# A change to a kernel

A Trainium2 kernel in Tile. Each change is traced through the code before it is run; then its result is given, and at the end why.

## The inputs

From the reference program:

~~~python
D_MODEL = 1024
BATCH = 1
SEQ = 256
DEPTH = 2
EPS = 1e-6
HEAD_DIM = 64
ATTN_Q_HEADS = 8
ATTN_KV_HEADS = 2
ATTN_GROUP = ATTN_Q_HEADS // ATTN_KV_HEADS
ATTN_WIDTH = ATTN_Q_HEADS * HEAD_DIM
KV_WIDTH = ATTN_KV_HEADS * HEAD_DIM
WINDOW = 128
ATTN_BLOCK = WINDOW
ROPE_THETA = 10000.0
SSM_HEADS = 8
SSM_HEAD_DIM = 64
SSM_WIDTH = SSM_HEADS * SSM_HEAD_DIM
SSM_GROUPS = 2
SSM_HEADS_PER_GROUP = SSM_HEADS // SSM_GROUPS
SSM_STATE = 128
CONV_WIDTH = 4
CONV_CH = SSM_WIDTH + 2 * SSM_GROUPS * SSM_STATE
CHUNK = 128
MIX_WIDTH = ATTN_WIDTH + SSM_WIDTH
IN_WIDTH = ATTN_WIDTH + 2 * KV_WIDTH + SSM_WIDTH + CONV_CH + SSM_HEADS
IN_SPLITS = [ATTN_WIDTH,
             ATTN_WIDTH + KV_WIDTH,
             ATTN_WIDTH + 2 * KV_WIDTH,
             ATTN_WIDTH + 2 * KV_WIDTH + SSM_WIDTH,
             ATTN_WIDTH + 2 * KV_WIDTH + SSM_WIDTH + CONV_CH]
FFN_DIM = 2816
N_EXPERTS = 8
TOP_K = 2
EXPERT_DIM = 3584
MOE_BLOCK = 256
N_DENSE = (DEPTH + 1) // 2
~~~

The reference program's inputs, by name, type and shape:

~~~text
x: float32 [1, 256, 1024]
c: float32 [1, 1024]
positions: int32 [1, 256]
ada_w: float32 [2, 1024, 6144]
ada_b: float32 [2, 6144]
norm_mix_g: float32 [2, 1024]
norm_ffn_g: float32 [2, 1024]
w_in: float32 [2, 1024, 2312]
w_out: float32 [2, 1024, 1024]
attn_sinks: float32 [2, 8]
conv_w: float32 [2, 4, 1024]
conv_b: float32 [2, 1024]
dt_bias: float32 [2, 8]
a_log: float32 [2, 8]
d_skip: float32 [2, 8]
ssm_norm_g: float32 [2, 512]
ffn_w_gate: float32 [1, 1024, 2816]
ffn_w_up: float32 [1, 1024, 2816]
ffn_w_down: float32 [1, 2816, 1024]
router_w: float32 [1, 1024, 8]
moe_w_gate: float32 [1, 8, 1024, 3584]
moe_w_up: float32 [1, 8, 1024, 3584]
moe_w_down: float32 [1, 8, 3584, 1024]
final_norm_g: float32 [1024]
~~~

## The kernel

This version passes the check below. Parts that the changes do not touch are left out, as marked.

~~~python
import numpy as np
from contextlib import ExitStack
import concourse.bass as bass
import concourse.tile as tile
from concourse import mybir
F32 = mybir.dt.float32
F32R = mybir.dt.float32r
I32 = mybir.dt.int32
U32 = mybir.dt.uint32
AF = mybir.ActivationFunctionType
OP = mybir.AluOpType
AX = mybir.AxisListType
P = 128
D = 1024
KT = D // P
T = 256
DEPTH = 2
EPS = 1e-6
IN_W = 2312
FFN = 2816
NE = 8
ED = 3584
CAP = P
NEG = -1.0e30
RAW = 2080
RAW_BUFS = 8
SPLIT_BUFS = 5
LOOK = 3
DT_Y = 2
DEC_Y = 1
LATE_I = 1
SM_LIMIT = 38
LIMIT = 168
HP_LIMIT = 50
LATE_LIMIT = 300
TWO_PI = [6.28125, 0.0019340515136718750, 1.25590001e-06, 1.15e-12]
def two_pi_parts():
    left = 2.0 * np.pi
    parts = []
    for bits in (9, 11, 11):
        e = np.floor(np.log2(left))
        q = 2.0 ** (e - bits + 1)
        v = np.floor(left / q) * q
        parts.append(float(v))
        left -= v
    parts.append(float(np.float32(left)))
    return parts
class Weight:
    def __init__(self, parts, nk, width):
        self.parts, self.half, self.width = parts, nk // 2, width
    def _at(self, which, k):
        t = self.parts[k // self.half][which]
        o = (k % self.half) * self.width
        return t[:, o:o + self.width]
    def hi(self, k, a=0, b=None):
        return self._at(0, k)[:, a:b]
    def lo(self, k, a=0, b=None):
        return self._at(1, k)[:, a:b]
class Stream:
# ... lines 60 to 73 left out
    def pump(self):
        while self.loaded < len(self.units):
            j = self.loaded
            if self.held < RAW_BUFS:
                self.held += 1
                self.load(j, [self.raw_pool.tile([P, RAW], F32, name="raw")])
# ... lines 80 to 107 left out
    def lend(self, limit, parts):
        self.spare.append((limit, parts))
        self.pump()
    def view(self, j, a, b):
        base = 0
        for t in self.tiles[j]:
            w = t.shape[-1]
            lo, hi = max(a, base), min(b, base + w)
            if lo < hi:
                yield lo - a, t[:, lo - base:hi - base]
            base += w
    def _split(self):
# ... lines 120 to 130 left out
        hi = self.split_pool.tile([P, RAW // 2], F32R, name="hi")
        lo = self.split_pool.tile([P, RAW // 2], F32R, name="lo")
        for o, t in self.view(j, a, a + h):
            w = t.shape[-1]
            nc.scalar.activation(hi[:, o:o + w], t, AF.Copy)
            nc.vector.tensor_tensor(lo[:, o:o + w], t, hi[:, o:o + w].bitcast(F32), op=OP.subtract)
        self.parts[j].append((hi, lo))
        self.split_half += 1
        self.split_count += 1
        if self.split_half == 2:
            self.split_unit, self.split_to = None, j + 1
            self.release(j)
        return True
    def prime(self, n=LOOK):
        while self.split_count < self.used_count + n and self._split():
            pass
    def take_cols(self, tag):
        parts = self.take(tag, 2).parts
        return [[[parts[n][i][:, k * 512:(k + 1) * 512] for i in range(2)] for k in range(2)] for n in range(2)]
    def take(self, tag, nk):
        j = self.next
        u = self.units[j]
        assert u["kind"] == "w" and u["tag"] == tag, (u["tag"], tag)
        self.next += 1
        while j not in self.parts or len(self.parts[j]) < 2:
            assert self._split()
        return Weight(self.parts.pop(j), nk, u["n"] // nk)
    def used(self):
        self.used_count += 1
        self.prime()
    def take_raw(self, tag):
        j = self.next
        u = self.units[j]
        assert u["kind"] == "raw" and u["tag"] == tag, (u["tag"], tag)
        self.next += 1
        return j, self.tiles[j][0]
    def release(self, j):
        if j in self.borrowed:
            self.spare.append(self.borrowed.pop(j))
        else:
            self.held -= 1
        self.pump()
def trunk(ctx, tc, x, c, positions, ada_w, ada_b, norm_mix_g, norm_ffn_g, w_in, w_out, attn_sinks,
# ... lines 174 to 176 left out
    V, A, G, PE = nc.vector, nc.scalar, nc.gpsimd, nc.tensor
    const = ctx.enter_context(tc.tile_pool(name="const", bufs=1))
    raw_pool = ctx.enter_context(tc.tile_pool(name="raws", bufs=RAW_BUFS))
    split_pool = ctx.enter_context(tc.tile_pool(name="splits", bufs=SPLIT_BUFS))
    act = ctx.enter_context(tc.tile_pool(name="act", bufs=1))
    psum = ctx.enter_context(tc.tile_pool(name="psum", bufs=1, space=bass.MemoryType.PSUM))
    def ps(tag):
        return psum.tile([P, 512], F32, name="ps_" + tag, tag=tag, bufs={"w": 3, "m": 3, "d": 1, "a": 1}[tag])
    def bcast_rows(src, n, off=0):
        return bass.AP(tensor=src.tensor, offset=src.offset + off, ap=[[0, P], [1, n]])
    units = []
    def add_w(tag, loads, n):
        units.append(dict(kind="w", tag=tag, loads=loads, n=n))
    def add_cols(tag, w2d, c0, width):
        for kh in range(2):
            src = w2d[kh * 512:(kh + 1) * 512, c0:c0 + width].rearrange("(k p) f -> p k f", p=P)
            add_w(tag, [(0, 4 * width, src)], 4 * width)
    def add_rows(tag, w2d, r0, nrow):
        src = w2d[r0:r0 + nrow * P, :].rearrange("(k p) f -> p k f", p=P)
        add_w(tag, [(0, nrow * D, src)], nrow * D)
    def add_ada(l, g, k):
        units.append(dict(kind="raw", tag=("ada", l, g, k), n=2048,
                          loads=[(0, 2048, ada_w[l, k * P:(k + 1) * P, g * 2048:(g + 1) * 2048])]))
    WIN = [("bc", 1792, 520), ("x", 1280, 512), ("q", 0, 512), ("kv", 512, 256), ("z0", 768, 256), ("z1", 1024, 256)]
    FIRST = (0, 2, 1, 3, 4, 5, 6, 7, 8)
    FIRST_FILL = {0: (0,), 1: (1, 2, 3)}
    def win_units(l):
        out_ = []
        for tag, c0, width in WIN:
            if width == 256:
                src = w_in[l, :, c0:c0 + width].rearrange("(k p) f -> p k f", p=P)
                out_.append(lambda s=src, t=tag: add_w((t, l), [(0, 8 * 256, s)], 8 * 256))
            else:
                for kh in range(2):
                    src = w_in[l, kh * 512:(kh + 1) * 512, c0:c0 + width].rearrange("(k p) f -> p k f", p=P)
                    out_.append(lambda s=src, t=tag, w=width: add_w((t, l), [(0, 4 * w, s)], 4 * w))
        return out_
    FCH = [(i * 512, min(512, FFN - i * 512)) for i in range((FFN + 511) // 512)]
    def ffn_units():
        out_ = []
        for ci, (c0, w) in enumerate(FCH):
            for half in range(0, w, 256):
                for wt, tag in ((ffn_w_gate[0], "g"), (ffn_w_up[0], "u")):
                    src = wt[:, c0 + half:c0 + half + 256].rearrange("(k p) f -> p k f", p=P)
                    out_.append(lambda s=src, t=tag: add_w((t, "ffn"), [(0, 2048, s)], 2048))
                src = ffn_w_down[0, c0 + half:c0 + half + 256, :].rearrange("(k p) f -> p k f", p=P)
                out_.append(lambda s=src: add_w(("d", "ffn"), [(0, 2048, s)], 2048))
        return out_
    def add_ada_half(l, part, k2):
        src = ada_w[l, k2 * 2 * P:(k2 + 1) * 2 * P, 4096 + part * D:4096 + (part + 1) * D].rearrange("(k p) f -> p k f", p=P)
        units.append(dict(kind="raw", tag=("adah", l, part, k2), n=2048, loads=[(0, 2048, src)]))
    WO_ORDER = (2, 3, 0, 1)
    def wo_units(l):
        for kp in WO_ORDER:
            add_rows(("wo", l), w_out[l], kp * 256, 2)
    def add_first(half, k2):
        rows = ada_w[0, k2 * 2 * P:(k2 + 1) * 2 * P, :]
        units.append(dict(kind="raw", tag=("first", half, k2), n=2048, loads=[
            (i * D, (i + 1) * D, rows[:, i * D + half * 512:i * D + half * 512 + 512].rearrange("(k p) f -> p k f", p=P))
            for i in range(2)]))
    for k2 in range(4):
        add_first(0, k2)
    FILL = (0, 0, 1, 2, 1, 2, 1, 3, 2)
    n = 0
    win0 = win_units(0)
    for i, j in enumerate(FIRST):
        win0[j]()
        for k2 in FIRST_FILL.get(i, ()):
            add_first(1, k2)
        for _ in range(FILL[i]):
            if n < KT:
                add_ada(0, 1, n)
            else:
                add_ada_half(0, 0, n - KT)
            n += 1
    assert n == KT + 4
    wo_units(0)
    for k2 in range(4):
        add_ada_half(0, 1, k2)
    n_ffn = 3 * FFN // 256
    n_late = 3 * KT
    ada_at = [(i + 1) * n_late // n_ffn - i * n_late // n_ffn for i in range(n_ffn)]
    n = 0
    for i, f in enumerate(ffn_units()):
        f()
        for _ in range(ada_at[i]):
            add_ada(1, n // KT, n % KT)
            n += 1
    for f in win_units(1):
        f()
    wo_units(1)
    def add_down(e, ch):
        for hf in range(2):
            r0 = ch * 512 + hf * 256
            if (e, ch, hf) == (NE - 1, 6, 1):
                src = moe_w_down[0, e, r0:r0 + 256, :].rearrange("(k p) f -> p k f", p=P)
                add_w(("d", e), [(n * D, (n + 1) * D, src[:, :, n * 512:(n + 1) * 512]) for n in range(2)], 2048)
            else:
                add_rows(("d", e), moe_w_down[0, e], r0, 2)
    first_moe = len(units)
# ... lines 277 to 285 left out
    S = Stream(nc, raw_pool, split_pool, units)
    jp = const.tile([P, P], F32)
    G.iota(jp, pattern=[[1, P]], base=0, channel_multiplier=-1, allow_small_or_imprecise_dtypes=True)
    iota_t = const.tile([P, T], F32)
    G.iota(iota_t, pattern=[[1, T]], base=1, channel_multiplier=0, allow_small_or_imprecise_dtypes=True)
    ident = const.tile([P, P], F32)
    V.tensor_scalar(ident, jp, 0.0, None, op0=OP.is_equal)
    tri = const.tile([P, P], F32)
    V.tensor_scalar(tri, jp, 0.0, None, op0=OP.is_ge)
    before = const.tile([P, P], F32)
    V.tensor_scalar(before, jp, 0.0, None, op0=OP.is_gt)
    BF = mybir.dt.bfloat16
    amask2 = const.tile([P, 2, T], BF)
    amask4 = const.tile([P, 4, P], BF)
    dmask4 = const.tile([P, 4, P], BF)
    identb = const.tile([P, P], BF)
# ... lines 302 to 304 left out
    for i in range(4):
        V.tensor_scalar(amask4[:, i, :], jp, 0.0, NEG, op0=OP.is_gt, op1=OP.mult)
        V.tensor_scalar(dmask4[:, i, :], jp, 0.0, NEG, op0=OP.is_lt, op1=OP.mult)
    V.tensor_copy(identb, ident)
    ones = const.tile([P, P], F32)
    V.memset(ones, 1.0)
    sel4 = const.tile([P, 1], F32)
    V.memset(sel4, 1.0 / 32.0)
    iota8 = const.tile([P, NE], F32)
    G.iota(iota8, pattern=[[1, NE]], base=0, channel_multiplier=0, allow_small_or_imprecise_dtypes=True)
    tok1 = const.tile([P, 2], F32)
    G.iota(tok1, pattern=[[P, 2]], base=1, channel_multiplier=1, allow_small_or_imprecise_dtypes=True)
    crow = act.tile([P, D], F32, name="crow", tag="misc")[0:8, 0:P]
    nc.scalar.dma_start(crow, bass.AP(tensor=c.tensor, offset=c.offset, ap=[[P, 8], [1, P]]))
    xtok = act.tile([P, 2, D], F32, name="xtok", tag="A8")
    for b in range(2):
        nc.sync.dma_start(xtok[:, b, :], x[0, b * P:(b + 1) * P, :])
    rows1 = act.tile([P, P], F32, name="rows1", tag="sq", bufs=3)
    rows2 = act.tile([P, P], F32, name="rows2", tag="sq", bufs=3)
# ... lines 324 to 326 left out
    ct = const.tile([P, KT], F32)
    p = ps("w")
    PE.transpose(p[:, 0:8], crow, ident[0:8, 0:8])
    V.tensor_scalar(ct, p[:, 0:8], 0.5, None, op0=OP.mult)
    cth = act.tile([P, KT], F32, name="cth", tag="amp", bufs=2)
    A.activation(cth, ct, AF.Tanh)
    V.scalar_tensor_tensor(ct, cth, 1.0, ct, op0=OP.add, op1=OP.mult)
    total = act.tile([P, 2], F32, name="total", tag="ftot")
    for b in range(2):
        junk = act.tile([P, D], F32, name="junk", tag="adar")
        started = A.activation(junk, xtok[:, b, :], AF.Square, accum_out=total[:, b:b + 1])
    with tc.issue_after(started.ins):
# ... lines 339 to 345 left out
        small = const.tile([P, 4, DEPTH * 8], F32)
# ... lines 347 to 349 left out
        pos_i = const.tile([P, 2], I32)
        nc.scalar.dma_start(pos_i, bass.AP(tensor=positions.tensor, offset=positions.offset, ap=[[1, P], [P, 2]]))
        ifr = const.tile([P, 32], F32)
        nc.scalar.dma_start(ifr, bcast_rows(inv_freq, 32))
        rw = const.tile([P, KT, NE], F32)
        nc.scalar.dma_start(rw, router_w[0].rearrange("(k p) e -> p k e", p=P))
    xT = const.tile([P, KT, T], F32)
    for b in range(2):
        for h in range(2):
            p = ps("w")
            for k in range(4):
                PE.transpose(p[:, k * P:(k + 1) * P], xtok[:, b, (4 * h + k) * P:(4 * h + k + 1) * P], ident)
            V.tensor_copy(xT[:, 4 * h:4 * h + 4, b * P:(b + 1) * P], p.rearrange("p (k t) -> p k t", k=4))
    vt = const.tile([P, P], F32)
    adab = const.tile([P, 96], F32)
    aneg = const.tile([P, DEPTH * 8], F32)
    def early_vectors():
        p = ps("w")
        PE.transpose(p[:, 0:112], rows2[0:112, :], ident[0:112, 0:112])
        V.tensor_copy(adab, p[:, 0:96])
        V.tensor_copy(vt[:, 112:128], p[:, 96:112])
    def late_vectors():
        p = ps("m")
        PE.transpose(p[:, 0:104], rows1[0:104, :], ident[0:104, 0:104])
        V.tensor_copy(vt[:, 0:104], p[:, 0:104])
        half = vt[:, col["ng"]:col["cw"] + 64]
        V.tensor_scalar(half, half, 0.5, None, op0=OP.mult)
        A.activation(aneg, alog_bc, AF.Exp)
        V.tensor_scalar(aneg, aneg, -1.0, None, op0=OP.mult)
    cs2 = const.tile([P, 2, 2, 64], F32)
    def angles():
        posf = const.tile([P, 2], F32)
        V.tensor_copy(posf, pos_i)
        tp = two_pi_parts()
        tmp = act.tile([P, 8, 2, 32], F32, name="tmp", tag="rm", bufs=2)
# ... lines 385 to 387 left out
        for w_ in range(2):
            kk = tmp[:, 1 + w_]
            quarter = 0.25 if w_ == 0 else 0.0
            MAGIC = 12582912.0
            V.tensor_scalar(kk, ang, 1.0 / (2.0 * np.pi), quarter, op0=OP.mult, op1=OP.add)
            V.tensor_scalar(kk, kk, MAGIC, -MAGIC, op0=OP.add, op1=OP.add)
            r = tmp[:, 3 + w_]
            V.scalar_tensor_tensor(r, kk, -tp[0], ang, op0=OP.mult, op1=OP.add)
            for part in tp[1:]:
                V.scalar_tensor_tensor(r, kk, -part, r, op0=OP.mult, op1=OP.add)
            lim = 3.1415925
            V.tensor_scalar(r, r, quarter * 2.0 * np.pi, lim, op0=OP.add, op1=OP.min)
            V.tensor_scalar(r, r, -lim, None, op0=OP.max)
            if w_ == 0:
                A.activation(cs2[:, 0, :, 0:32], r, AF.Sin)
                V.tensor_copy(cs2[:, 0, :, 32:64], cs2[:, 0, :, 0:32])
            else:
                A.activation(cs2[:, 1, :, 32:64], r, AF.Sin)
                V.tensor_scalar(cs2[:, 1, :, 0:32], cs2[:, 1, :, 32:64], -1.0, None, op0=OP.mult)
    modT = [const.tile([P, 48], F32, name=f"modT{l}") for l in range(DEPTH)]
    ada_ps = {}
    def ada_step(l, g, k):
        j, t = S.take_raw(("ada", l, g, k))
        if k == 0:
            ada_ps[0] = ps("a")
        p = ada_ps[0]
        for i in range(4):
            PE.matmul(p[32 * i:32 * i + 32, :], ct[:, k:k + 1].to_broadcast([P, 32]), t[:, i * 512:(i + 1) * 512],
                      start=(k == 0), stop=(k == KT - 1))
        S.release(j)
        if k == KT - 1:
            ada_out(l, g, p)
    def first_step(half, k2):
        j, t = S.take_raw(("first", half, k2))
        if k2 == 0:
            ada_ps[0] = ps("a")
        p = ada_ps[0]
        for k in range(2):
            for i in range(2):
                q = k * 2 + i
                PE.matmul(p[32 * q:32 * q + 32, :], ct[:, k2 * 2 + k:k2 * 2 + k + 1].to_broadcast([P, 32]),
                          t[:, i * D + k * 512:i * D + (k + 1) * 512], start=(k2 == 0), stop=(k2 == 3))
        S.release(j)
        if k2 == 3:
            ada_ps[1] = act.tile([P, D], F32, name="adar", tag="adar")[:, 0:512]
            A.activation(ada_ps[1], p, AF.Copy)
    def first_out(half):
        r = ada_ps[1]
        p2 = ps("a")
        for i in range(4):
            PE.transpose(p2[:, i * P:(i + 1) * P], r[:, i * P:(i + 1) * P], ident)
        pv = p2.rearrange("p (j c) -> p c j", j=4)[:, 0:P:32, :]
        dst = modT[0][:, 0:16].rearrange("p (c h j) -> p h c j", c=2, h=2)[:, half]
        bias = adab[:, 0:16].rearrange("p (c h j) -> p h c j", c=2, h=2)[:, half]
        V.tensor_tensor(dst, pv[:, 0:2, :], bias, op=OP.add)
        V.tensor_tensor(dst, pv[:, 2:4, :], dst, op=OP.add)
    ada_acc = {}
    def ada_late(l, g, k):
        j, t = S.take_raw(("ada", l, g, k))
        if k == 0:
            ada_acc[g] = act.tile([P, 2048], F32, name="adacc", tag=("A8", "B8", "xbc")[g])
            V.tensor_scalar(ada_acc[g], t[:, 0:2048], ct[:, 0:1], None, op0=OP.mult)
        else:
            V.scalar_tensor_tensor(ada_acc[g], t[:, 0:2048], ct[:, k:k + 1], ada_acc[g], op0=OP.mult, op1=OP.add)
        S.release(j)
        if k == KT - 1:
            p = ps("a")
            for i in range(4):
                PE.matmul(p[32 * i:32 * i + 32, :], ones[:, 0:32], ada_acc[g][:, i * 512:(i + 1) * 512], start=True, stop=True)
            ada_out(l, g, p)
    def ada_out(l, g, p):
        r = act.tile([P, D], F32, name="adar", tag="adar")[:, 0:512]
        A.activation(r, p, AF.Copy)
        p2 = ps("a")
        for i in range(4):
            PE.transpose(p2[:, i * P:(i + 1) * P], r[:, i * P:(i + 1) * P], ident)
        pv = p2.rearrange("p (j c) -> p c j", j=4)[:, 0:P:32, :]
        V.tensor_tensor(modT[l][:, g * 16:(g + 1) * 16].rearrange("p (c j) -> p c j", c=4), pv,
                        adab[:, l * 48 + g * 16:l * 48 + (g + 1) * 16].rearrange("p (c j) -> p c j", c=4), op=OP.add)
    def ada_half(l, part, k2):
        j, t = S.take_raw(("adah", l, part, k2))
        if k2 == 0:
            ada_ps[0] = ps("a")
        p = ada_ps[0]
        for k in range(2):
            kk = k2 * 2 + k
            for i in range(2):
                q = k * 2 + i
                PE.matmul(p[32 * q:32 * q + 32, :], ct[:, kk:kk + 1].to_broadcast([P, 32]),
                          t[:, k * D + i * 512:k * D + (i + 1) * 512], start=(k2 == 0), stop=(k2 == 3))
        S.release(j)
        if k2 == 3:
            r = act.tile([P, D], F32, name="adar", tag="adar")[:, 0:512]
            A.activation(r, p, AF.Copy)
            p2 = ps("a")
            for i in range(4):
                PE.transpose(p2[:, i * P:(i + 1) * P], r[:, i * P:(i + 1) * P], ident)
            pv = p2.rearrange("p (j c) -> p c j", j=4)[:, 0:P:32, :]
            o0 = 32 + part * 8
            dst = modT[l][:, o0:o0 + 8].rearrange("p (c j) -> p c j", c=2)
            V.tensor_tensor(dst, pv[:, 0:2, :], adab[:, l * 48 + o0:l * 48 + o0 + 8].rearrange("p (c j) -> p c j", c=2), op=OP.add)
            V.tensor_tensor(dst, pv[:, 2:4, :], dst, op=OP.add)
    def mod(l, i):
        return modT[l][:, i * 8:(i + 1) * 8]
    def rsqrt(ss, scale, n, tag):
        v = act.tile([P, 2 * n], F32, name="rs_v", tag="rs_v")
        vh = v[:, n:2 * n]
        ti = act.tile([P, n], I32, name="rs_i", tag="rs_i")
        y = act.tile([P, n], I32, name="rs_y" + tag, tag="rs_y" + tag)
        t = act.tile([P, n], F32, name="rs_t", tag="rs_t")
# ... lines 498 to 508 left out
    class Norm:
        def __init__(self, total=None):
            self.p, self.total = None, total
        def add(self, k):
            if self.p is None:
                self.p = ps("m")
            sq = act.tile([P, T], F32, name="sq", tag="sq", bufs=3)
            A.activation(sq, xT[:, k, :], AF.Square)
            i = k % 4
            PE.matmul(self.p[32 * i:32 * i + 32, 0:T], ones[:, 0:32], sq, start=(k < 4), stop=(k >= 4))
        def rstd(self):
            if self.total is not None:
                return rsqrt(self.total, 1.0 / D, 2, "n")
            part = act.tile([P, T], F32, name="npart", tag="sq", bufs=3)
            A.activation(part, self.p[:, 0:T], AF.Copy)
            p2 = ps("m")
            for b in range(2):
                PE.matmul(p2[:, b:b + 1], part[:, b * P:(b + 1) * P], sel4, start=True, stop=True)
            return rsqrt(p2[:, 0:2], 1.0 / D, 2, "n")
        def rstd_bc(self):
            y = self.rstd()
            p3 = ps("m")
            for b in range(2):
                PE.matmul(p3[:, b * P:(b + 1) * P], y[:, b:b + 1].to_broadcast([P, P]), ident, start=True, stop=True)
            return p3[:, 0:T]
    def make_amp(l, which, ks=slice(0, KT)):
        amp = act.tile([P, KT], F32, name="amp", tag="amp", bufs=2)
        g = vt[:, col["nmg" if which == 0 else "nfg"] + l * 8:][:, 0:8]
        V.scalar_tensor_tensor(amp[:, ks], mod(l, 3 * which + 1)[:, ks], 1.0, g[:, ks], op0=OP.add, op1=OP.mult)
        return amp
    def modulate(norm, l, which, amp):
        h = (act.tile([P, KT, T], F32R, name="act_hi", tag="act_hi"), act.tile([P, KT, T], F32R, name="act_lo", tag="act_lo"))
        modulate_part(norm.rstd_bc(), l, which, amp, h, range(KT))
        return h
    def modulate_part(r, l, which, amp, h, ks):
        hi, lo = h
        sh = mod(l, 3 * which)
        for k in ks:
            t = act.tile([P, T], F32, name="nt", tag="sq", bufs=3)
            V.scalar_tensor_tensor(t, xT[:, k, :], amp[:, k:k + 1], r, op0=OP.mult, op1=OP.mult)
            A.activation(hi[:, k, :], t, AF.Identity, bias=sh[:, k:k + 1])
            V.scalar_tensor_tensor(lo[:, k, :], t, sh[:, k:k + 1], hi[:, k, :].bitcast(F32), op0=OP.add, op1=OP.subtract)
    def mm3(o_, s_hi, s_lo, m_hi, m_lo, start, stop):
        PE.matmul(o_, s_hi, m_hi, start=start, stop=False, skip_group_check=True)
        PE.matmul(o_, s_hi, m_lo, start=False, stop=False, skip_group_check=True)
        PE.matmul(o_, s_lo, m_hi, start=False, stop=stop, skip_group_check=True)
    chains = []
    def spawn(gen):
        chains.append([gen, 0])
    def tick(n=1):
        for _ in range(n):
            for ch in list(chains):
                if ch[1] > 0:
                    ch[1] -= 1
                    continue
                try:
                    w_ = next(ch[0])
                    ch[1] = (w_ or 1) - 1
                except StopIteration:
                    chains.remove(ch)
    def drain():
        while chains:
            tick()
    filler = []
    def fill():
        if filler:
            for f in filler.pop(0):
                f()
# ... lines 577 to 601 left out
    def feat_tile(l, h, tag):
        banks = [ps("w"), ps("w")] + [ps("m")] * (tag == "bc")
        for kh in range(2):
            feat_half(l, h, tag, banks, kh)
        return banks
# ... lines 607 to 624 left out
    def hv(t):
        return t.rearrange("p (h d) -> p h d", h=8)
    def per_head(t):
        return t[:, :, None].to_broadcast([P, 8, 64])
    def mixer(l, h, second=None, third=None):
        xbc = act.tile([P, 8, T], F32, name="xbc", tag="xbc")
        zy = act.tile([P, 2, 2, 512], F32, name="zy", tag="B8")
        zs, yv = zy[:, 0], zy[:, 1]
        xx = act.tile([P, 2, 2, 512], F32, name="xx", tag="A8")
        xs, xd = xx[:, 0], xx[:, 1]
        mix = xs.rearrange("p b (a t) -> p (b a) t", t=T)
        misc = act.tile([P, 4, T], F32, name="misc", tag="misc")
        cx = act.tile([P, 2, 512], F32, name="cx", tag="cx")
        qr = act.tile([P, 2, 512], F32, name="qr", tag="qr")
        vtok = misc[:, 0].rearrange("p (b t) -> p b t", b=2)
        kr = act.tile([P, 2, P], F32, name="kr", tag="kr")
        qT = xbc[:, 0:4, :]
        hcols = slice(l * 8, (l + 1) * 8)
        dv = act.tile([P, 6, 16], F32, name="dv", tag="dv")
        dta = act.tile([P, 16], F32, name="dta", tag="dta")
        acs = act.tile([P, 16], F32, name="acs", tag="acs")
        nacs = act.tile([P, 16], F32, name="nacs", tag="nacs")
        eac = act.tile([P, 16], F32, name="eac", tag="eac")
# ... lines 648 to 651 left out
        gs = act.tile([P, 2, 2], F32, name="gs", tag="gs")
        hp = act.tile([P, 512], F32, name="hp", tag="hp")
        dt = dv[:, 5, :]
        def rope(src, nh, b, dst):
            n = nh * 64
            m1 = act.tile([P, 512], F32, name="rm1", tag="rm", bufs=2)
            m2 = act.tile([P, 512], F32, name="rm2", tag="rm", bufs=2)
# ... lines 659 to 673 left out
        def k_chain(bs):
            for b in range(2):
                rope(bs[b][:, 0:P], 2, b, kr[:, b, :])
                A.activation(vtok[:, b, :], bs[b][:, P:2 * P], AF.Copy)
            yield 1
            p = ps("m")
            for b in range(2):
                PE.transpose(p[:, b * P:(b + 1) * P], kr[:, b, :], ident)
            yield 1
            late["kT"] = misc[:, 1]
            A.activation(late["kT"], p[:, 0:T], AF.Copy)
            ready.add("k")
        def attn_unit(n, g, hf):
# ... lines 687 to 689 left out
            sm = act.tile([P, 512], F32, name="sm", tag="sm", bufs=4)
# ... lines 691 to 700 left out
            st = act.tile([P, 4, 4], F32, name="st", tag="st", bufs=3)
# ... lines 702 to 725 left out
            pt = act.tile([P, nb, nh, P], F32, name="pt", tag="pt", bufs=2)
# ... lines 727 to 758 left out
        def mix_chain(g):
            yield from wait_for("win", *(("attn",) + u for u in units_a if u[1] == g))
            mhi, mlo = mixed
            i = 2 * g
            A.activation(mhi[:, i:i + 2, :], mix[:, i:i + 2, :], AF.Copy)
            V.tensor_tensor(mlo[:, i:i + 2, :], mix[:, i:i + 2, :], mhi[:, i:i + 2, :].bitcast(F32), op=OP.subtract)
            ready.add(("mix", g))
        def conv(b0, b1, base):
# ... lines 767 to 776 left out
            for i in range(base, base + 4, 2):
                th = act.tile([P, 512], F32, name="th", tag="rm", bufs=2)
# ... lines 779 to 784 left out
        def wait_for(*keys):
            while not all(k in ready for k in keys):
                yield 1
# ... lines 788 to 843 left out
        def decay(ch, g):
# ... lines 845 to 851 left out
            mt = act.tile([P, 4, P], F32, name="mt", tag="mt" if ch == 0 else "sm", bufs=2 if ch == 0 else 4)
# ... lines 853 to 864 left out
        def x_chain(b0, b1):
# ... lines 866 to 887 left out
            for ch in range(2):
# ... lines 889 to 901 left out
                if ch == 1:
                    t_ = act.tile([P, 512], F32, name="yo", tag="rm", bufs=2)
# ... lines 904 to 966 left out
        mhi = act.tile([P, KT, T], F32R, name="mx_hi", tag="act_hi")
        mlo = act.tile([P, KT, T], F32R, name="mx_lo", tag="act_lo")
# ... lines 969 to 971 left out
    def out_proj(l, m, norm, route=None):
        mhi, mlo, ready = m
        banks = [ps("w"), ps("w"), ps("w"), ps("d")]
        for n, kp in enumerate(WO_ORDER):
            while (("mix", kp) if kp < 2 else ("ssm", kp - 2)) not in ready:
                tick()
            if l == 1 and n == 0:
                assert {"y", "k", "qt"} <= ready
                S.lend(first_moe + LIMIT, lambda: [act.tile([P, D], F32, name="slot", tag=t) for t in ("cx", "qr")])
            w = S.take(("wo", l), 2)
            if n == 3 and route:
                route.prepare()
                S.lend(first_moe + LATE_LIMIT, lambda: [act.tile([P, D], F32, name="slot", tag=t) for t in ("misc", "adar")])
            for k in range(2):
                kk_ = 2 * kp + k
                last = n == 3 and k == 1
                for m_ in range(8):
                    b = banks[m_ // 2][:, (m_ % 2) * T:(m_ % 2 + 1) * T]
                    mm3(b, w.hi(k, m_ * P, (m_ + 1) * P), w.lo(k, m_ * P, (m_ + 1) * P), mhi[:, kk_, :], mlo[:, kk_, :],
                        n == 0 and k == 0 and m_ % 2 == 0, last)
                    if last:
                        V.scalar_tensor_tensor(xT[:, m_, :], b, mod(l, 2)[:, m_:m_ + 1], xT[:, m_, :], op0=OP.mult, op1=OP.add)
                        norm.add(m_)
                        if route:
                            route.add(m_)
                    if m_ == 3:
                        tick()
                S.used()
                tick()
        assert not chains
    def ffn(h, fill):
        hi, lo = h
        fill = list(fill)
        dn = [ps("w"), ps("w"), ps("w"), ps("d")]
        nh = FFN // 256
        count = [0]
        def filler():
            count[0] += 1
            for _ in range(ada_at[count[0] - 1]):
                fill.pop(0)()
        def proj(tag, i):
            b = ps("m")
            w = S.take((tag, "ffn"), 8)
            for hf in range(2):
                for m_ in range(2):
                    for k in range(4 * hf, 4 * hf + 4):
                        mm3(b[:, m_ * T:(m_ + 1) * T], w.hi(k, m_ * P, (m_ + 1) * P), w.lo(k, m_ * P, (m_ + 1) * P),
                            hi[:, k, :], lo[:, k, :], k == 0 and m_ == 0, k == KT - 1)
                S.used()
            filler()
            return b
        def down(i, hh, hl):
            w = S.take(("d", "ffn"), 2)
            for k in range(2):
                for m_ in range(8):
                    mm3(dn[m_ // 2][:, (m_ % 2) * T:(m_ % 2 + 1) * T], w.hi(k, m_ * P, (m_ + 1) * P),
                        w.lo(k, m_ * P, (m_ + 1) * P), hh[:, k, :], hl[:, k, :],
                        i == 0 and k == 0 and m_ % 2 == 0, i == nh - 1 and k == 1)
                S.used()
            filler()
        for i in range(nh):
            g = proj("g", i)
            u = proj("u", i)
            sg = act.tile([P, 512], F32, name="sg", tag="rm", bufs=2)
            A.activation(sg, g, AF.Silu)
            V.tensor_tensor(sg, sg, u, op=OP.mult)
            hh = act.tile([P, 2, T], F32R, name="hh", tag="mt", bufs=2)
            hl = act.tile([P, 2, T], F32R, name="hl", tag="pt", bufs=2)
            sgv = sg.rearrange("p (a b) -> p a b", a=2)
            A.activation(hh, sgv, AF.Copy)
            V.tensor_tensor(hl, sgv, hh.bitcast(F32), op=OP.subtract)
            down(i, hh, hl)
        assert not fill
        return dn
    def overflow(cnt_i, slot, gfull, htok_h, htok_l):
        ecol = act.tile([P, 1], F32, name="ecol", tag="ecol")
        V.memset(ecol, 0.0)
        cnt = nc.values_load(cnt_i[0:1, 0:1], min_val=0, max_val=T)
        with tc.If(cnt > CAP):
            with tc.For_i(0, NE, 1) as e:
                overflow_expert(e, ecol, slot, gfull, htok_h, htok_l)
    def overflow_expert(e, ecol, slot, gfull, htok_h, htok_l):
        sel = act.tile([P, NE], F32, name="osel", tag="osel")
        V.tensor_scalar(sel, iota8, ecol, None, op0=OP.is_equal)
        junk = act.tile([P, NE], F32, name="ojunk", tag="ojunk")
        so = act.tile([P, 2], F32, name="oso", tag="oso")
        mvo = act.tile([P, 2, 2], F32, name="omv", tag="omv")
        oh = act.tile([P, 2, P], F32, name="ooh", tag="kr")
# ... lines 1060 to 1065 left out
        V.tensor_scalar(ecol, ecol, 1.0, None, op0=OP.add)
# ... lines 1067 to 1069 left out
        info = act.tile([P, 2], F32, name="oinfo", tag="oinfo")
        V.tensor_copy(info, p_[:, 0:2])
        xg = act.tile([P, KT, P], F32, name="oxg", tag="xbc")
# ... lines 1073 to 1080 left out
        def load(w, r0, c0):
            t = act.tile([P, 512], F32, name="ow", tag="sm", bufs=4)
            nc.sync.dma_start(t, w[0, bass.ds(e, 1), r0:r0 + P, c0:c0 + 512].rearrange("e p f -> p (e f)"))
            return t
        y = (ps("w"), ps("m"))
        for ch in range(7):
# ... lines 1087 to 1092 left out
            sg = act.tile([P, 512], F32, name="osg", tag="mt", bufs=2)
# ... lines 1094 to 1098 left out
            ht = act.tile([P, 512], F32, name="oht_", tag="pt", bufs=2)
# ... lines 1100 to 1104 left out
        yt = act.tile([P, 2, 512], F32, name="oys", tag="qr")
# ... lines 1106 to 1108 left out
        oht = act.tile([P, T], F32, name="ooht", tag="sq", bufs=3)
# ... lines 1110 to 1114 left out
    class Route:
        def __init__(self, amp, norm):
            self.amp, self.norm = amp, norm
        def prepare(self):
            amp, sh = self.amp, mod(1, 3)
            xr = act.tile([P, 2, KT, P], F32, name="xr", tag="xbc")
# ... lines 1121 to 1123 left out
            self.rwa = act.tile([P, 8, KT, NE], F32, name="rwa", tag="hp")[:, 0]
            V.tensor_tensor(self.rwa, rw, amp[:, :, None].to_broadcast([P, KT, NE]), op=OP.mult)
            self.lb = act.tile([P, NE], F32, name="lb", tag="lb")
            self.mv = act.tile([P, 2, NE, 2], F32, name="mv", tag="mv")
# ... lines 1128 to 1140 left out
        def add(self, k):
            for b in range(2):
                PE.matmul(self.lg[:, b * NE:(b + 1) * NE], xT[:, k, b * P:(b + 1) * P], self.rwa[:, k, :],
                          start=(k == 0 and b == 0), stop=(k == KT - 1), skip_group_check=True)
            if k % 4 == 3:
                hf = k // 4
                for b in range(2):
                    p_ = ps("d" if hf and b else "w")
                    for j in range(4):
                        PE.matmul(p_[:, j * P:(j + 1) * P], xT[:, hf * 4 + j, b * P:(b + 1) * P], self.diag[:, hf * 4 + j, :],
                                  start=True, stop=True)
                    self.xp.append((hf, b, p_))
    def moe(route):
        r = route.norm.rstd()
        lo8 = act.tile([P, 2, NE], F32, name="lo8", tag="lo8")
        mx = act.tile([P, 2, 8], F32, name="mx8", tag="mx8")
        ix = act.tile([P, 2, 8], U32, name="ix8", tag="ix8")
        gg = act.tile([P, 2, 2], F32, name="gg", tag="gg")
        dd = act.tile([P, 3, 2], F32, name="dd", tag="dd")
        oh8 = act.tile([P, 2, 2, NE], F32, name="oh8", tag="oh8")
        og8 = act.tile([P, 2, 2, NE], F32, name="og8", tag="og8")
        gfull = act.tile([P, 2, NE], F32, name="gfull", tag="gfull")
        msk = act.tile([P, 2, NE], F32, name="msk", tag="msk")
        slot = act.tile([P, 2, NE], F32, name="slot", tag="slot")
# ... lines 1165 to 1178 left out
        htok_h = act.tile([P, 2, D], F32R, name="htok_h", tag="A8")
        htok_l = act.tile([P, 2, D], F32R, name="htok_l", tag="B8")
        for hf, b, p_ in route.xp:
            sl = slice(hf * 512, (hf + 1) * 512)
            t = act.tile([P, 512], F32, name="ht", tag="sm", bufs=4)
# ... lines 1184 to 1186 left out
        S.lend(first_moe + LIMIT, lambda: [act.tile([P, 2 * D], F32, name="slot", tag="xbc")])
        S.lend(first_moe + SM_LIMIT, lambda: [act.tile([P, 512], F32, name="slot", tag="sm", bufs=4) for _ in range(4)])
# ... lines 1189 to 1197 left out
        cmax = act.tile([P, 1], F32, name="cmax", tag="cmax")
# ... lines 1199 to 1202 left out
        cnt_i = act.tile([P, 1], I32, name="cnt_i", tag="cnt_i")
        V.tensor_copy(cnt_i, cmax)
        inf = act.tile([P, NE, 2], F32, name="inf", tag="inf")
        def onehot(e):
            oh = act.tile([P, 2, 2, P], F32R, name="oh", tag="hp")
            for q in range(2):
                for b in range(2):
                    V.tensor_scalar(oh[:, b, q, :], iota_t[:, 0:P], slot[:, b, e + q:e + q + 1], None, op0=OP.is_equal)
            return oh
        def info(e, oh):
            p_ = ps("m")
            for q in range(2):
                for b in range(2):
                    PE.matmul(p_[:, q * 2:q * 2 + 2], oh[:, b, q, :].bitcast(F32), mv[:, b, e + q, :],
                              start=(b == 0), stop=(b == 1))
            V.tensor_copy(inf[:, e:e + 2, :], p_[:, 0:4].rearrange("p (q c) -> p q c", q=2))
        xg = [act.tile([P, KT, 2, P], F32R, name=t, tag=t) for t in ("act_hi", "act_lo")]
# ... lines 1220 to 1232 left out
        def gather(e, oh):
            return [lambda k2=k2: gather_part(oh, k2) for k2 in range(4)] + [lambda: info(e, oh)]
        pend = []
        def step_pend():
            if pend:
                pend.pop(0)()
# ... lines 1239 to 1253 left out
        def transp(sg):
            p_ = ps("m")
            for j in range(4):
                PE.transpose(p_[:, j * P:(j + 1) * P], sg[:, j * P:(j + 1) * P], ident)
            hh = act.tile([P, 4, P], F32R, name="hh", tag="mt", bufs=2)
            hl = act.tile([P, 4, P], F32R, name="hl", tag="pt", bufs=2)
            pv = p_.rearrange("p (j s) -> p j s", j=4)
            A.activation(hh, pv, AF.Copy)
            V.tensor_tensor(hl, pv, hh.bitcast(F32), op=OP.subtract)
            return hh, hl
# ... lines 1264 to 1278 left out
        def combine(e, y):
            gcol = inf[:, e, 1:2]
            yh, yl = [], []
            for n_ in range(2):
                yh.append(act.tile([P, 512], F32R, name="yh", tag="sm", bufs=4))
                yl.append(act.tile([P, 512], F32R, name="yl", tag="sm", bufs=4))
                A.activation(yh[n_], y[n_], AF.Copy, scale=gcol)
                V.scalar_tensor_tensor(yl[n_], y[n_], gcol, yh[n_].bitcast(F32), op0=OP.mult, op1=OP.subtract)
            oht = act.tile([P, T], F32R, name="oht", tag="kr")
            V.tensor_scalar(oht, iota_t, inf[:, e, 0:1], None, op0=OP.is_equal)
            def piece(m2):
                p_ = ps("m")
                for k in range(2):
                    m_ = m2 * 2 + k
                    c0 = m_ % 4 * P
                    PE.matmul(p_[:, k * T:(k + 1) * T], yh[m_ // 4][:, c0:c0 + P], oht, start=True, stop=False)
                    PE.matmul(p_[:, k * T:(k + 1) * T], yl[m_ // 4][:, c0:c0 + P], oht, start=False, stop=True)
                for k in range(2):
                    m_ = m2 * 2 + k
                    V.scalar_tensor_tensor(xT[:, m_, :], p_[:, k * T:(k + 1) * T], mod(1, 5)[:, m_:m_ + 1], xT[:, m_, :],
                                           op0=OP.mult, op1=OP.add)
# ... lines 1300 to 1302 left out
        for e in range(NE):
            if e == 4:
                overflow(cnt_i, slot, gfull, htok_h, htok_l)
                S.lend(first_moe + LATE_LIMIT, lambda: [act.tile([P, D], F32, name="slot", tag=t) for t in ("cx", "qr")])
                S.lend(first_moe + LATE_LIMIT, lambda: [act.tile([P, 2 * D], F32, name="slot", tag="xbc")])
            parts = gather(0, onehot(0)) if e == 0 else ()
            if e == 0:
                parts.append(lambda: S.lend(first_moe + HP_LIMIT, lambda: [
                    act.tile([P, 512], F32, name="slot", tag=t, bufs=b) for t, b in (("hp", 1), ("rm", 2), ("mt", 2), ("pt", 2))]))
            for ch in range(7):
# ... lines 1313 to 1324 left out
                sg = act.tile([P, 512], F32, name="sg", tag="rm", bufs=2)
# ... lines 1326 to 1339 left out
                prev = (sg, e, ch, y)
        assert not pend
        finish(prev[1], prev[3], fin, inf, lambda: down(prev[1], prev[2], prev[3], *tail))
    def prefinish(e, inf):
        rows = act.tile([P, 2, D], F32, name="rows", tag="xbc")
        gate, fgb = rows[:, 0], rows[:, 1]
        nc.scalar.dma_start(fgb, bcast_rows(final_norm_g, D))
        for hf in range(2):
            p_ = ps("m")
            for k in range(4):
                kk_ = hf * 4 + k
                PE.matmul(p_[:, k * P:(k + 1) * P], mod(1, 5)[:, kk_:kk_ + 1].to_broadcast([P, P]), ident, start=True, stop=True)
            A.activation(gate[:, hf * 512:(hf + 1) * 512], p_, AF.Copy)
        oht = act.tile([P, T], F32R, name="oht", tag="kr")
        V.tensor_scalar(oht, iota_t, inf[:, e, 0:1], None, op0=OP.is_equal)
        banks = {}
        for hf, b in ((0, 0), (0, 1), (1, 0)):
            banks[hf, b] = ps("w" if hf else "m")
            xbank(hf, b, banks[hf, b])
        return gate, fgb, oht, banks
    def xbank(hf, b, p_):
        for k in range(4):
            PE.matmul(p_[:, k * P:(k + 1) * P], xT[:, hf * 4 + k, b * P:(b + 1) * P], ident,
                      start=(k == 0), stop=False, skip_group_check=True)
    def finish(e, y, fin, inf, last_down):
# ... lines 1365 to 1369 left out
        ot = act.tile([P, 2, D], F32, name="ot", tag="A8")
        ss = act.tile([P, 2, 2], F32, name="fss", tag="gs")
        sq = act.tile([P, D], F32, name="fsq", tag="adar")[:, 0:512]
        yhs = act.tile([P, 2, 512], F32R, name="yhs", tag="qr")
        for hf in range(2):
            sl = slice(hf * 512, (hf + 1) * 512)
            t = act.tile([P, 512], F32, name="yt", tag="sm", bufs=4)
            yh = yhs[:, hf]
            yl = act.tile([P, 512], F32R, name="yl", tag="rm", bufs=2)
            V.scalar_tensor_tensor(t, y[hf], gcol, gate[:, sl], op0=OP.mult, op1=OP.mult)
            A.activation(yh, t, AF.Copy)
            V.tensor_tensor(yl, t, yh.bitcast(F32), op=OP.subtract)
            for b in range(2):
# ... lines 1383 to 1387 left out
        tot = act.tile([P, 2], F32, name="ftot", tag="ftot")
        V.tensor_tensor(tot, ss[:, :, 0], ss[:, :, 1], op=OP.add)
        r = rsqrt(tot, 1.0 / D, 2, "n")
        for b in range(2):
            for hf in range(2):
                sl = slice(hf * 512, (hf + 1) * 512)
                if hf:
                    A.activation(ot[:, b, sl], ot[:, b, sl], AF.Copy, scale=r[:, b:b + 1])
                else:
                    V.tensor_scalar(ot[:, b, sl], ot[:, b, sl], r[:, b:b + 1], None, op0=OP.mult)
                nc.sync.dma_start(out[0, b * P:(b + 1) * P, sl], ot[:, b, sl])
    rbc = Norm(total).rstd_bc()
    for k2 in range(4):
# ... lines 1401 to 1403 left out
    h = (act.tile([P, KT, T], F32R, name="act_hi", tag="act_hi"), act.tile([P, KT, T], F32R, name="act_lo", tag="act_lo"))
# ... lines 1405 to 1407 left out
    def second():
        first_out(1)
        late_vectors()
        amps.append(make_amp(0, 0, slice(4, KT)))
    def third():
        modulate_part(rbc, 0, 0, amps[0], h, range(4, KT))
    steps = [lambda k=k: ada_step(0, 1, k) for k in range(KT)] + [lambda k2=k2: ada_half(0, 0, k2) for k2 in range(4)]
    for n in FILL:
        filler.append(steps[:n])
        steps = steps[n:]
    m = mixer(0, h, second, third)
    norm = Norm()
    out_proj(0, m, norm)
    amp = make_amp(0, 1)
    h = modulate(norm, 0, 1, amp)
    for k2 in range(4):
        ada_half(0, 1, k2)
    dn = ffn(h, [lambda n=n: ada_late(1, n // KT, n % KT) for n in range(n_late)])
    norm = Norm()
    for m_ in range(8):
        V.scalar_tensor_tensor(xT[:, m_, :], dn[m_ // 2][:, (m_ % 2) * T:(m_ % 2 + 1) * T], mod(0, 5)[:, m_:m_ + 1],
                               xT[:, m_, :], op0=OP.mult, op1=OP.add)
        norm.add(m_)
# ... lines 1431 to 1437 left out
_INS = ["x", "c", "positions", "ada_w", "ada_b", "norm_mix_g", "norm_ffn_g", "w_in", "w_out", "attn_sinks", "conv_w",
        "conv_b", "dt_bias", "a_log", "d_skip", "ssm_norm_g", "ffn_w_gate", "ffn_w_up", "ffn_w_down", "router_w",
        "moe_w_gate", "moe_w_up", "moe_w_down", "final_norm_g"]
def inv_freq_table():
    return (10000.0 ** (-np.arange(0, 64, 2) / 64.0)).astype(np.float32)
def kernel(**inputs):
# ... lines 1444 to 1447 left out
    for name in _INS:
        a = np.ascontiguousarray(inputs[name])
        arrays["in_" + name] = a
        args.append(nc.dram_tensor("in_" + name, a.shape, mybir.dt.from_np(a.dtype), kind="ExternalInput").ap())
    f = inv_freq_table()
    arrays["in_inv_freq"] = f
    args.append(nc.dram_tensor("in_inv_freq", f.shape, mybir.dt.from_np(f.dtype), kind="ExternalInput").ap())
    args.append(nc.dram_tensor("out_0", (1, T, D), F32, kind="ExternalOutput").ap())
# ... lines 1456 to 1460 left out
~~~

## The check

Each version is built for the chip and then run in the instruction-level simulator with its race detector on. The run must end, and the outputs must be finite and agree with the reference within bounds. A version can fail by a data race, a semaphore race, a deadlock, NaN or inf, wrong values, a read of memory that it has not written, or a refusal by the build. The simulator fills memory that was never written with NaN and refuses most reads of bytes that still belong to an earlier tile. Tile gives a tile its slot at its first write; tiles of one tag take their slots in the order in which the code first writes them, while other ready work may be reordered; a deadlock over slots is found when the kernel is built.

## Change 1, to the kernel above

~~~diff
--- before.py
+++ after.py
@@ -236,7 +236,7 @@
             for i in range(2)]))
     for k2 in range(4):
         add_first(0, k2)
-    FILL = (0, 0, 1, 2, 1, 2, 1, 3, 2)
+    FILL = (0, 0, 1, 1, 1, 2, 1, 1, 1)
     n = 0
     win0 = win_units(0)
     for i, j in enumerate(FIRST):
@@ -244,23 +244,23 @@
         for k2 in FIRST_FILL.get(i, ()):
             add_first(1, k2)
         for _ in range(FILL[i]):
-            if n < KT:
-                add_ada(0, 1, n)
-            else:
-                add_ada_half(0, 0, n - KT)
+            add_ada(0, 1, n)
             n += 1
-    assert n == KT + 4
+    assert n == KT
     wo_units(0)
     for k2 in range(4):
-        add_ada_half(0, 1, k2)
+        add_ada_half(0, 0, k2)
     n_ffn = 3 * FFN // 256
-    n_late = 3 * KT
+    n_late = 3 * KT + 4
     ada_at = [(i + 1) * n_late // n_ffn - i * n_late // n_ffn for i in range(n_ffn)]
     n = 0
     for i, f in enumerate(ffn_units()):
         f()
         for _ in range(ada_at[i]):
-            add_ada(1, n // KT, n % KT)
+            if n < 4:
+                add_ada_half(0, 1, n)
+            else:
+                add_ada(1, (n - 4) // KT, (n - 4) % KT)
             n += 1
     for f in win_units(1):
         f()
@@ -455,6 +455,32 @@
             for i in range(4):
                 PE.matmul(p[32 * i:32 * i + 32, :], ones[:, 0:32], ada_acc[g][:, i * 512:(i + 1) * 512], start=True, stop=True)
             ada_out(l, g, p)
+    def half_late(l, part, k2):
+        j, t = S.take_raw(("adah", l, part, k2))
+        if k2 == 0:
+            ada_acc[3] = act.tile([P, D], F32, name="adacc", tag="cx")
+        acc = ada_acc[3]
+        for k in range(2):
+            kk = k2 * 2 + k
+            tk = t[:, k * D:(k + 1) * D]
+            if kk == 0:
+                V.tensor_scalar(acc, tk, ct[:, 0:1], None, op0=OP.mult)
+            else:
+                V.scalar_tensor_tensor(acc, tk, ct[:, kk:kk + 1], acc, op0=OP.mult, op1=OP.add)
+        S.release(j)
+        if k2 == 3:
+            p = ps("a")
+            for i in range(2):
+                PE.matmul(p[32 * i:32 * i + 32, :], ones[:, 0:32], acc[:, i * 512:(i + 1) * 512], start=True, stop=True)
+            r = act.tile([P, D], F32, name="adar", tag="adar")
+            A.activation(r[0:64, 0:512], p[0:64, :], AF.Copy)
+            p2 = ps("a")
+            for i in range(4):
+                PE.transpose(p2[:, i * P:i * P + 64], r[0:64, i * P:(i + 1) * P], ident[0:64, 0:64])
+            pv = p2.rearrange("p (j c) -> p c j", j=4)[:, 0:64:32, :]
+            o0 = 32 + part * 8
+            V.tensor_tensor(modT[l][:, o0:o0 + 8].rearrange("p (c j) -> p c j", c=2), pv,
+                            adab[:, l * 48 + o0:l * 48 + o0 + 8].rearrange("p (c j) -> p c j", c=2), op=OP.add)
     def ada_out(l, g, p):
         r = act.tile([P, D], F32, name="adar", tag="adar")[:, 0:512]
         A.activation(r, p, AF.Copy)
@@ -1411,7 +1437,7 @@
         amps.append(make_amp(0, 0, slice(4, KT)))
     def third():
         modulate_part(rbc, 0, 0, amps[0], h, range(4, KT))
-    steps = [lambda k=k: ada_step(0, 1, k) for k in range(KT)] + [lambda k2=k2: ada_half(0, 0, k2) for k2 in range(4)]
+    steps = [lambda k=k: ada_step(0, 1, k) for k in range(KT)]
     for n in FILL:
         filler.append(steps[:n])
         steps = steps[n:]
@@ -1421,8 +1447,9 @@
     amp = make_amp(0, 1)
     h = modulate(norm, 0, 1, amp)
     for k2 in range(4):
-        ada_half(0, 1, k2)
-    dn = ffn(h, [lambda n=n: ada_late(1, n // KT, n % KT) for n in range(n_late)])
+        ada_half(0, 0, k2)
+    dn = ffn(h, [lambda k2=k2: half_late(0, 1, k2) for k2 in range(4)] +
+             [lambda n=n: ada_late(1, n // KT, n % KT) for n in range(3 * KT)])
     norm = Norm()
     for m_ in range(8):
         V.scalar_tensor_tensor(xT[:, m_, :], dn[m_ // 2][:, (m_ % 2) * T:(m_ % 2 + 1) * T], mod(0, 5)[:, m_:m_ + 1],
~~~

### Trace

1. The diff, hunk by hunk.
 - `FILL` becomes `(0, 0, 1, 1, 1, 2, 1, 1, 1)`. It sets how many `ada` raw units follow each of the nine first weight units.
 - The fill loop adds only `add_ada(0, 1, n)`, and the assert becomes `n == KT`. After `wo_units(0)`, the four half units are now `(0, 0, k2)`, formerly `(0, 1, k2)`.
 - `n_late` becomes 28. Among the ffn units, the first four late raw units are `("adah", 0, 1, n)` and the other 24 are `("ada", 1, g, k)`.
 - New `half_late`: an accumulator of tag "cx", [128, 1024] F32; PSUM tag "a" twice; tag "adar"; a write to `modT[l][:, o0:o0+8]`.
 - `steps` loses its four `ada_half(0, 0, k2)` entries.
 - After `modulate`, the loop calls `ada_half(0, 0, k2)`, and `ffn` receives four `half_late` closures before the 24 `ada_late` ones.

2. Fill counts. The sum of `FILL` is 0+0+1+1+1+2+1+1+1 = 8 = KT, so the assert holds. `steps` has eight entries, sliced 0,0,1,1,1,2,1,1,1, and each filler entry carries as many closures as the stream carries `ada` raw units at that place. `take_raw` asserts the tag `("ada", 0, 1, k)`, with k rising 0 to 7 on both sides. The calls of `fill()` lie in left-out lines, but the number of entries remains nine. The tag order agrees as far as the printed lines show.

3. Order after the mixer. Units run `wo` four times, then `adah (0,0,0..3)`, then the ffn units. Consumption runs `out_proj` (four `take(("wo", l), 2)`), then `ada_half(0, 0, 0..3)`, then `ffn`. The assert inside `take_raw` therefore sees `("adah", 0, 0, k2)` each time, and no tag mismatch arises.

4. The ffn interleave. n_ffn = 3*2816//256 = 33 and n_late = 28. `ada_at[i]` is 28(i+1)//33 − 28i//33: i=0 gives 0, i=1 gives 56//33 − 0 = 1, i=16 gives 476//33 − 448//33 = 14 − 13 = 1, i=32 gives 28 − 27 = 1. The values telescope to 28. The `fill` list has 4 + 24 = 28 closures, popped by the same `ada_at` after each g, u or d unit, so `assert not fill` holds. In the stream n=0..3 gives `("adah", 0, 1, n)`, matching `half_late(0, 1, k2)`; n=4 gives `add_ada(1, 0, 0)` and n=27 gives `add_ada(1, 2, 7)`, matching the last `ada_late`.

5. Is `half_late` itself legal and right? At k2=0, `t` holds two row blocks of D columns, since `add_ada_half` loads `"(k p) f -> p k f"`, 2048 columns wide. For kk=0 the `tensor_scalar` writes all 1024 columns of `acc`; kk=1..7 multiply by `ct[:, kk:kk+1]` and add. Operands are SBUF F32 starting at partition 0. At k2=3 two matmuls with `ones[:, 0:32]` write p rows 0–31 and 32–63, each 512 columns, start and stop both true, so no accumulation is left over from the bank. The ACT copy reads `p[0:64, :]`, exactly the written rows. The four transposes take [64, 128] with a 64×64 identity and write columns i*128 to i*128+63. The view `[:, 0:64:32, :]` picks c=0 and 32 for each j, all written. Column o0 + 4c + j then holds feature 512c + 128j + p, the layout the two-halves form gives. Closed.

6. Slot use of `half_late`. Tag "cx" is [P, 2, 512] F32 in `mixer`, the same 4 KiB. Its only tile in the ffn phase is `adacc`; mixer 1 first writes its own `cx` later, and the lending of tag "cx" happens in `out_proj` with l == 1. The tags of `ada_late` are A8, B8 and xbc, so none is shared. No cycle appears: `adacc` is released after the two matmuls, which need only bank "a", and that is freed by the ACT copy.

7. Which modulation columns moved in time? `ada_half(l, part, k2)` writes `o0 = 32 + part * 8`. Part 0 therefore writes `modT[0][:, 32:40]`, and part 1 writes 40:48. With `mod(l, i)` = `modT[l][:, i*8:(i+1)*8]`, part 0 is `mod(0, 4)` and part 1 is `mod(0, 5)`.

8. Who reads `mod(0, 4)` first? `make_amp(l, which)` uses `mod(l, 3 * which + 1)`. `make_amp(0, 1)` therefore reads `mod(0, 4)`, all eight columns, since `ks` defaults to `slice(0, KT)`. The changed tail, in order, is:
`amp = make_amp(0, 1)`
`h = modulate(norm, 0, 1, amp)`
`for k2 in range(4): ada_half(0, 0, k2)`
Columns 32:40 are written only when k2 == 3 in that last loop, after the read in program order. Formerly `steps` carried `ada_half(0, 0, k2)` into the mixer's fill, ahead of `make_amp`; that hunk removes it.

9. Does any other writer fill columns 32:40 of `modT[0]` earlier? `first_out` writes within `modT[0][:, 0:16]`. `ada_step(0, 1, k)` ends in `ada_out(0, 1, p)`, which writes 16:32. `ada_late` uses l = 1, hence `modT[1]`. `half_late(0, 1, ...)` writes 40:48. No other printed line writes these columns before the read; the tile comes from `const.tile([P, 48], F32, ...)`, the only one of its name, in the first pool opened, so no earlier tile supplies those bytes. Left-out lines near the call site are not guessed at.

10. Can scheduling rescue it? Dependencies are tracked in trace order, so a read traced before the write is followed by the write, as a write-after-read. `ada_half`'s final `tensor_tensor` into 32:40 must therefore wait for `make_amp`'s `scalar_tensor_tensor`. On every schedule the Vector instruction reads bytes nothing has written. The tile already has its slot through the `first_out` writes, so the build has no missing slot to stumble on.

11. Consequence. The simulator's fill for such bytes is NaN: `amp` would be NaN in all columns, then `nt`, `act_hi`, `act_lo` and the whole ffn. The first event is the `make_amp(0, 1)` read itself; NaN is its effect.

12. Other moved reads. `mod(0, 5)` is read by the residual loop after `ffn` returns, and `half_late` at k2=3 falls among the first ffn fillers, so it is written in time. `mod(0, 3)` and `mod(0, 2)` (16:32) are completed by `ada_step` k=7 in the mixer, before `out_proj` and `modulate`. Only `mod(0, 4)` is late.

13. Weighing. Counts, tags, slots and the new arithmetic close. One fault stands and is certain on every schedule: `make_amp(0, 1)` reads `modT[0][:, 32:40]` before `ada_half(0, 0, 3)` writes it. The forecast is a failure by a read of never-written memory at that instruction; if the simulator reports the fill value instead of the read, it would appear as NaN.

Verdict before the run: it reads memory that it has not written, or goes out of bounds (chance of passing: 2 in 100).

### Result

The version read memory that it had not written, or went out of bounds.

~~~text
RuntimeError: Attempt to read data for sbuf tensor modT0_192 (id: 45) accessed memory that's uninitialized
~~~

## Trying a fix

Steps 8 to 10 found this fault: the message's `modT0_192` is the tile of `modT[0]`, whose columns 32:40 `make_amp(0, 1)` reads. The repair must finish `ada_half(0, 0, 3)` before that read; moving the loop above it keeps the changed stream order.

~~~diff
--- before.py
+++ after.py
@@ -1445,8 +1445,8 @@
     norm = Norm()
     out_proj(0, m, norm)
+    for k2 in range(4):
+        ada_half(0, 0, k2)
     amp = make_amp(0, 1)
     h = modulate(norm, 0, 1, amp)
-    for k2 in range(4):
-        ada_half(0, 0, k2)
     dn = ffn(h, [lambda k2=k2: half_late(0, 1, k2) for k2 in range(4)] +
              [lambda n=n: ada_late(1, n // KT, n % KT) for n in range(3 * KT)])
~~~

`ada_half(0, 0, 3)` now writes columns 32:40 ahead of `make_amp(0, 1)`, so the read gets a data dependency. `modulate` takes no unit, so the stream order stays `wo`, `adah`, ffn. The `norm` bank has tag "m" and the loop uses "a" and "adar", so no slot cycle appears. What remains is the risk that the early stop hid a fault in `half_late` or in the spacing of `FILL`; the trace closes most of it. Chance of passing: 90 in 100.

The patched version passed the check.

The run confirms that `ada_half(0, 0, k2)` above `make_amp(0, 1)` removes the refused read, and that the late accumulator in "cx" passes alongside it; no hunk was run alone, and the patched version was not run on a chip. It cures the fault with a data dependency that the values need. The change's place for the loop behind `modulate` is given up, so the modulation multiplies can no longer go ahead of that loop's result.

## Why change 1 failed

A tile's column range must be written, in the order in which the code is traced, before a Vector instruction reads it. A dependency keeps the traced order, so outside a `tc.For_i` body a writer traced later is held behind the reader and cannot supply the value. The rule comes from the code's order and the message.

In the kernel before the change, `steps` carried these calls through the mixer, and their units stood ahead of the `wo` units, so `take_raw` had consumed them before `out_proj` took its first unit. The loop after `modulate` computed part 1 there, whose reader comes only after `ffn`.

A chip would be harmed too (not run): by the code's order, `amp` would be formed from whatever those SBUF bytes held, and that scales the ffn input.

The trace in hindsight. The forecast was right. Step 8 decided it by setting `make_amp`'s columns against the position of the moved loop; step 9 ruled out other printed writers and step 10 other schedules, and all three hold. Recounted: `FILL` sums to 8, `n_late` is 28, `ada_at` totals 28, and the fourth `half_late` falls at the fifth ffn unit. Step 6 says too much in "none is shared": the accumulator tags differ, but `half_late` and `ada_late` both take PSUM tag "a", and `ada_late` also takes tag "adar" through `ada_out`. It also names only the lending of "cx" in `out_proj`; `moe` lends it again at `e == 4`, later still. The verdict rests on neither point. Steps 2 and 9 admit that left-out lines hold the `fill()` calls and some code near the call site. The message settles that the read is refused, not reported as NaN. The patched version keeps `half_late`, its "cx" slot and the new counts, so in the simulator those doubts of steps 2 to 6 are closed too. The runs showed no second fault.

To carry over. When a change moves the computation of one part of a shared tile to a later place, map each column range to its readers and check that every reader still follows the writer in program order. Matching stream tags and counts do not show this.
